# A change to a kernel

A Trainium2 kernel in Tile. Each change is traced through the code before it is run; then its result is given, and at the end why.

## The inputs

From the reference program:

~~~python
D_MODEL = 1024
BATCH = 1
SEQ = 512
DEPTH = 1
DEC_BATCH = 8
DEC_SEQ = 8
PAST_LEN = 4096
PAGE_SIZE = 128
N_HEADS_A = 8
HEAD_DK = 128
HEAD_DV = 128
D_QK = N_HEADS_A * HEAD_DK
D_VA = N_HEADS_A * HEAD_DV
D_CONV = 2 * D_QK + D_VA
CONV_W = 4
DELTA_CHUNK = 64
MLP_CHUNK = 128
N_GROUPS_B = 8
D_B = 1024
GROUP_DIM_B = D_B // N_GROUPS_B
D_FF = ((8 * D_MODEL // 3 + 255) // 256) * 256
SPLIT_POINTS = (D_CONV,
                D_CONV + D_VA,
                D_CONV + D_VA + N_HEADS_A,
                D_CONV + D_VA + 2 * N_HEADS_A,
                D_CONV + D_VA + 2 * N_HEADS_A + 2 * D_B)
D_IN = D_CONV + D_VA + 2 * N_HEADS_A + 2 * D_B + 2 * D_MODEL
kernel_name = "hybrid_gdn_chunkmlp_decoder_step"
_drawn_inputs = setup_inputs
def setup_inputs(seed: int = 0) -> dict:
    key = jax.random.key(seed)
    ks = jax.random.split(key, 24)
    f32 = jnp.float32
    def nrm(k, shape, scale):
        return jax.random.normal(k, shape, f32) * scale
    def gain(k, shape):
        return 1.0 + 0.05 * jax.random.normal(k, shape, f32)
    dt = jax.random.uniform(ks[8], (DEPTH, N_HEADS_A), f32, 0.001, 0.1)
    return {
        "x_prompt": nrm(ks[0], (BATCH, SEQ, D_MODEL), 1.0),
        "x_sample": nrm(ks[1], (DEC_BATCH, DEC_SEQ, D_MODEL), 1.0),
        "state_delta": nrm(ks[2], (DEPTH, DEC_BATCH, N_HEADS_A, HEAD_DK, HEAD_DV), 0.1),
        "state_conv": nrm(ks[3], (DEPTH, DEC_BATCH, CONV_W - 1, D_CONV), 1.0),
        "norm_pre_mix": gain(ks[4], (DEPTH, D_MODEL)),
        "w_in": nrm(ks[5], (DEPTH, D_MODEL, D_IN), D_MODEL ** -0.5),
        "conv_w": nrm(ks[6], (DEPTH, CONV_W, D_CONV), CONV_W ** -0.5),
        "a_log": jnp.log(jax.random.uniform(ks[7], (DEPTH, N_HEADS_A), f32, 1.0, 16.0)),
        "dt_bias": jnp.log(jnp.expm1(dt)),
        "delta_norm_w": gain(ks[9], (DEPTH, HEAD_DV)),
        "sgu_ln_w": gain(ks[10], (DEPTH, D_B)),
        "sgu_ln_b": nrm(ks[11], (DEPTH, D_B), 0.02),
        "w_spatial": nrm(ks[12], (DEPTH, N_GROUPS_B, MLP_CHUNK, MLP_CHUNK), MLP_CHUNK ** -0.5),
        "b_spatial": 1.0 + 0.1 * jax.random.normal(ks[13], (DEPTH, N_GROUPS_B, MLP_CHUNK), f32),
        "w_proj_a": nrm(ks[14], (DEPTH, D_VA, D_MODEL), D_VA ** -0.5),
        "w_proj_b": nrm(ks[15], (DEPTH, D_B, D_MODEL), D_B ** -0.5),
        "w_out": nrm(ks[16], (DEPTH, D_MODEL, D_MODEL), D_MODEL ** -0.5),
        "norm_post_mix": gain(ks[17], (DEPTH, D_MODEL)),
        "norm_pre_ffn": gain(ks[18], (DEPTH, D_MODEL)),
        "w_ffn_in": nrm(ks[19], (DEPTH, D_MODEL, 2 * D_FF), D_MODEL ** -0.5),
        "w_ffn_out": nrm(ks[20], (DEPTH, D_FF, D_MODEL), D_FF ** -0.5),
        "norm_post_ffn": gain(ks[21], (DEPTH, D_MODEL)),
    }
def setup_inputs(seed=0):
    import zlib
    import numpy as np
    out = dict(_drawn_inputs(seed))
    spreads = {}
    factors = {'sgu_ln_b': 2.835}
    for name, (base, spread) in spreads.items():
        noise = np.random.default_rng([zlib.crc32(name.encode()), seed]).standard_normal(out[name].shape)
        drawn = base * np.exp(spread * noise) if base else spread * noise
        out[name] = __import__('jax').numpy.asarray(drawn.astype(out[name].dtype))
    for name, factor in factors.items():
        out[name] = (out[name] * factor).astype(out[name].dtype)
    return out
~~~

## The kernel

This version passes the check below. Parts that the changes do not touch are left out, as marked.

~~~python
from contextlib import ExitStack
import concourse.bass as bass
import concourse.tile as tile
from concourse import mybir
F32 = mybir.dt.float32
F32R = mybir.dt.float32r
BF16 = mybir.dt.bfloat16
AF = mybir.ActivationFunctionType
ALU = mybir.AluOpType
P = 128
D = 1024
KT = 8
NS = 64
NP = 512
T = NS + NP
SPL = NS + 2 * P
HF = (slice(0, SPL), slice(SPL, T))
H = 8
DFF = 2816
FT = DFF // P
NB = 32
EPS = 1e-6
C_Q, C_K, C_V, C_Z, C_AB, C_U, C_VM, C_GA, C_GB = 0, 1024, 2048, 3072, 4096, 4112, 5136, 6160, 7184
CONSTS = ["ident", "mneg", "mneg_s", "seqm4", "ones", "triu", "triu_s", "ones_s", "tril_s", "seqm"]
LATE = CONSTS[1:4]
# ... lines 26 to 29 left out
    same = (s[:, None] // 8) == (s[None, :] // 8)
# ... lines 31 to 44 left out
    off, cols = {}, 0
# ... lines 46 to 53 left out
HOST_CONSTS, CONST_OFF = _host_consts()
KH = KT // 2
TH = T // 2
SH = NS // 2
A_HIGH, A_LOW, LEAD = 6, 4, 4
RATIO = (1, 3)
DT = (0, 1, 3)
FILL = {
# ... lines 62 to 71 left out
def tcol(t):
    return (0, NS) if t == 0 else (NS + P * (t - 1), P)
def build(tc, I, O):
    with ExitStack() as ctx:
        _build(ctx, tc, I, O)
def _build(ctx, tc, I, O):
    nc = tc.nc
    V, S, G, TE = nc.vector, nc.scalar, nc.gpsimd, nc.tensor
# ... lines 80 to 83 left out
    def pool(name, bufs, **kw):
        return tc.tile_pool(name=name, bufs=bufs, **kw)
    cst = ctx.enter_context(pool("cst", 1))
    wp = ctx.enter_context(pool("wp", 2))
    xk = ctx.enter_context(pool("xk", 2))
    evp = ctx.enter_context(pool("evp", 7))
# ... lines 90 to 94 left out
    def mmt():
        return mm.tile([P, 512], F32, name="mmps", tag="mmps")
    def bank():
        return pg.tile([P, 512], F32, name="bank", tag="bank")
    def ev(w=T):
        return evp.tile([P, 611], F32, name="ev", tag="ev")[:, :w]
    def tt(out, a, b, op):
        V.tensor_tensor(out=out, in0=a, in1=b, op=op)
    def stt(out, a, s, b, op0, op1):
        V.scalar_tensor_tensor(out=out, in0=a, scalar=s, in1=b, op0=op0, op1=op1)
    def ts(out, a, s1, op0, s2=None, op1=None):
        if op1 is None:
            V.tensor_scalar(out=out, in0=a, scalar1=s1, scalar2=None, op0=op0)
        else:
            V.tensor_scalar(out=out, in0=a, scalar1=s1, scalar2=s2, op0=op0, op1=op1)
    def act(out, a, f, scale=1.0, accum=None):
        return S.activation(out=out, in_=a, func=f, scale=scale, accum_out=accum)
    def rsqrt(out, a, eps, tmp, root=None):
        if eps is not None:
            ts(a, a, eps, ALU.add)
        act(out, a, AF.Sqrt)
        V.reciprocal(out=out, in_=out)
        stt(tmp, out, -0.5, out, ALU.mult, ALU.mult)
        tt(tmp, tmp, a, ALU.mult)
        stt(out, tmp, 1.5, out, ALU.add, ALU.mult)
        if root is not None:
            tt(root, out, a, ALU.mult)
    def rpow(out, a):
        G.tensor_tensor(out=out, in0=a, in1=mhalf[:a.shape[0]], op=ALU.pow)
    ident = cst.tile([P, P], F32, name="ident")
    warm = cst.tile([P, 1], F32, name="warm")
    V.memset(warm, 1.0)
    act(warm, warm, AF.Gelu)
    mhalf = cst.tile([P, 1], F32, name="mhalf")
    V.memset(mhalf, -0.5)
    co0, co1 = CONST_OFF["mneg"][0], CONST_OFF["ones"][0]
    con = gcp.tile([P, co1 - co0], F32, name="con")
    def c(n):
        o, (r, w) = CONST_OFF[n]
        return con[:r, o - co0:o - co0 + w] if n in LATE else con2[:r, o - co1:o - co1 + w]
# ... lines 135 to 137 left out
    npm = p0.tile([P, D], F32, name="npm", bufs=1)
    for t in range(5):
        _, n = tcol(t)
        xt0[t] = p0.tile([P, D], F32, name=f"xt{t}", tag="xt", bufs=5)
# ... lines 142 to 145 left out
    fcol = gcp.tile([P, 97], F32, name="fcol")
    def convc(tap, tile_i):
        return fcol[:, tap * 24 + tile_i:tap * 24 + tile_i + 1]
    dnw = fcol[:, 96:97]
    def norm_tile(src, n):
        e = ev(611)
        ss, junk = e[:, 608:611], e[:, :512].bitcast(BF16)
        for q, a in enumerate(src):
            act(junk[:n, :a.shape[1]], a[:n], AF.Square, scale=1.0 / 32.0, accum=ss[:n, 2 * q:2 * q + 1])
        if len(src) > 1:
            stt(ss[:n, 0:1], ss[:n, 0:1], EPS, ss[:n, 2:3], ALU.add, ALU.add)
        else:
            ts(ss[:n, 0:1], ss[:n, 0:1], EPS, ALU.add)
        rpow(ss[:n, 1:2], ss[:n, 0:1])
        return ss[:, 1:2]
    def split_fm(src, t, hi, lo):
        o, n = tcol(t)
        for q in range(2):
            ps = bank()
            pv = ps.rearrange("p (a b) -> p a b", b=P)[:, :, :n]
            for j in range(4):
                k = 4 * q + j
                TE.transpose(pv[:, j], src[q][:n, j * P:(j + 1) * P], ident[:n, :n])
            ks = slice(4 * q, 4 * q + 4)
            S.copy(out=hi[:, ks, o:o + n], in_=pv)
            tt(lo[:, ks, o:o + n], pv, hi[:, ks, o:o + n], ALU.subtract)
    def big(p, nm, tag):
        return p.tile([P, KT, T], F32R, name=nm, tag=tag)
    def fm_tiles(p, nm, tag):
        return big(p, nm + "h", tag), big(p, nm + "l", tag)
    def pack(dst, h_, l_):
        G.tensor_copy(dst[:, :NS], h_[:, :NS])
        G.tensor_copy(dst[:, NS:], l_[:, :NS])
    def fold(ps):
        tmp = ev(ps.shape[1])[:NS]
        S.copy(out=tmp, in_=ps[NS:])
        tt(ps[:NS], ps[:NS], tmp, ALU.add)
    def cols(a):
        return [a[:, k] for k in range(a.shape[1])]
    XH_, XL_ = fm_tiles(xk, "x", "xk")
    for t in range(5):
        _, n = tcol(t)
        r = norm_tile([xt0[t]], n)
        xs = p0.tile([P, D], F32, name="xs", tag="xs", bufs=4)
# ... lines 190 to 195 left out
    feat = p0.tile([P, P], F32, name="feat", bufs=1)
# ... lines 197 to 201 left out
    S.copy(out=fcol, in_=ps[:, 0:97])
    ph0.close()
    def wsplit(raw, hi, lo):
        S.copy(out=hi, in_=raw)
        tt(lo, raw, hi, ALU.subtract)
    def wunit(w, col, k0, nk, wq=None):
        raw = wp.tile([P, KT, P], F32, name="wraw", tag="wraw", bufs=2)
        ld(out=raw[:, :nk], in_=w[k0 * P:(k0 + nk) * P, col:col + P].rearrange("(k p) m -> p k m", p=P))
        hi = (wq or wp).tile([P, KT, P], F32R, name="whi", tag="whi")
        lo = (wq or wp).tile([P, KT, P], F32R, name="wlo", tag="wlo")
        wsplit(raw[:, :nk], hi[:, :nk], lo[:, :nk])
        return hi, lo
    def part(ps, hf, unit, k0, n, nk, hi, lo):
        wh, wl = unit
        for j in range(n):
            k = k0 + j
            for i, (a, b) in enumerate(((wh, hi), (wh, lo), (wl, hi))):
                TE.matmul(ps, lhsT=a[:, j, :], rhs=b[k][:, HF[hf]],
                          start=(k == 0 and i == 0), stop=(k == nk - 1 and i == 2))
    def half_ps(hf):
        return mmt()[:, :HF[hf].stop - HF[hf].start]
    def fm(w, col, hi, lo, evac, nk=KT):
        pss = [half_ps(0), half_ps(1)]
        for k0 in range(0, nk, KT):
            n = min(KT, nk - k0)
            unit = wunit(w, col, k0, n)
            for hf in range(2):
                part(pss[hf], hf, unit, k0, n, nk, hi, lo)
                if k0 + n == nk:
                    evac(hf, pss[hf], HF[hf])
    def units(w, col, nk, wq=None):
        for k0 in range(0, nk, KT):
            n = min(KT, nk - k0)
            yield wunit(w, col, k0, n, wq if k0 + KT <= nk else None), k0, n
    def fm_half(hf, us, hi, lo, evac, nk=KT):
        ps = half_ps(hf)
        for unit, k0, n in us:
            part(ps, hf, unit, k0, n, nk, hi, lo)
        evac(hf, ps, HF[hf])
    def split(src, hi, lo):
        S.copy(out=hi, in_=src)
        tt(lo, src, hi, ALU.subtract)
    gad = dr.tile([KT, P, T], F32, name="gad")
    pgd = dr.tile([KT, P, T], F32, name="pgd")
    def gate(col, dst, m, f=AF.Sigmoid):
        sg = ev()
        fm(w_in, col + m * P, xh, xl, lambda hf, ps, sl: act(sg[:, sl], ps, f))
        st(out=dst[m], in_=sg)
    ug, last = {}, {}
    def u_tile(g):
        ug[g] = ev()
        def evac(hf, ps, sl):
            last["u"] = act(ug[g][:, sl], ps, AF.Gelu)
        fm(w_in, C_U + g * P, xh, xl, evac)
# ... lines 256 to 260 left out
    con2 = gv.tile([P, HOST_CONSTS.shape[1] - co1], F32, name="con2")
    vtm = gv.tile([P, 5, D], F32, name="vtm")
    wst = gv.tile([P, 8, P], F32, name="wst")
    wbt = gv.tile([NS, 8, NS], F32, name="wbt")
    bsp = gv.tile([P, 8, P], F32, name="bsp")
    ab = gcp.tile([P, 5, 16], F32, name="ab")
    V.memset(ab[:, 0], 0.0)
    NV, CW = 1040, 348
    CH = ((0, 346), (346, 694), (694, 1040))
    pw = ExitStack()
    wv = pw.enter_context(pool("wv", 1))
    lnw = wv.tile([P, 2, D], F32, name="lnw")
    sx = [wv.tile([P, P], F32R, name=f"sx{k}") for k in range(KT)]
    def third(i):
        c0, c1 = CH[i]
        w, e = c1 - c0, min(c1, D)
        raw, hi, lo = (wv.tile([P, KT, CW], d, name=nm, tag=nm, bufs=2)
                       for d, nm in ((F32, "vraw"), (F32R, "vh"), (F32R, "vl")))
        for k0 in (0, 4):
            rows = slice(k0 * P, (k0 + 4) * P)
            ld(out=raw[:, k0:k0 + 4, :e - c0],
               in_=w_in[rows, C_VM + c0:C_VM + e].rearrange("(k p) m -> p k m", p=P))
            if c1 > D:
                ld(out=raw[:, k0:k0 + 4, e - c0:w], in_=w_in[rows, C_AB:C_AB + 16].rearrange("(k p) m -> p k m", p=P))
        return raw, hi, lo, w
    def third_split(raw, hi, lo, w):
        for k0 in (0, 4):
            ks = slice(k0, k0 + 4)
            wsplit(raw[:, ks, :w], hi[:, ks, :w], lo[:, ks, :w])
        return hi, lo
# ... lines 291 to 317 left out
    def v_norm(t, n):
        vt = vtm[:n, t]
        bs = wv.tile([P, 2, 6], F32, name="bs", tag="bs", bufs=2)
        mv = wv.tile([P, 4], F32, name="mv", tag="mv", bufs=2)
        for q in range(2):
            V.bn_stats(out=bs[:n, q], in_=vt[:, q * 512:(q + 1) * 512])
        V.bn_aggr(out=mv[:n, 0:2], in_=bs[:n])
# ... lines 325 to 339 left out
    w2 = third_split(*raw2)
# ... lines 341 to 344 left out
    wsn = wv.tile([P, 8, P], F32, name="wsn")
    st(out=wsn, in_=I["w_spatial"][0].rearrange("g i j -> i g j"))
    wbn = wv.tile([NS, 8, 8], F32, name="wbn")
    for s in range(8):
        st(out=wbn[s * 8:(s + 1) * 8], in_=I["w_spatial"][0, :, 0:8, 0:8].rearrange("g i j -> i g j"))
    wbe = wv.tile([NS, 8, NS], F32, name="wbe")
# ... lines 351 to 366 left out
    def okt(nm, dt=F32):
        return ok.tile([P, T], dt, name=nm, tag="ok")
    gat = gcp.tile([P, 12, 5, H], F32, name="gat")
    dtb = gcp.tile([P, 2, H], F32, name="dtb")
    ld(out=dtb[:, 0], in_=I["dt_bias"][0].partition_broadcast(P))
    ld(out=dtb[:, 1], in_=I["a_log"][0].partition_broadcast(P))
    EA = gcp.tile([P, 6, H], F32, name="ea")
    E1 = EA[:, 0:5]
    X, _, Z, Z2, GL, BETA, GC, EGN, EKD, SSK, SSQ, SSO = (gat[:, i] for i in range(12))
    gm_s = gcp.tile([NS, 8, H], F32, name="gm_s")
    EGL = gcp.tile([P, 4, H], F32, name="egl")
    EGS = gcp.tile([P, 8, H], F32, name="egs")
    gcd = dr.tile([H, T], F32, name="gcd")
    def gates_a():
        a_, b_ = ab[:, :, 0:H], ab[:, :, H:16]
        def bc5(x):
            return x.unsqueeze(1).broadcast_to([P, 5, H])
# ... lines 384 to 388 left out
        V.reciprocal(out=Z, in_=Z)
# ... lines 390 to 401 left out
        V.reciprocal(out=BETA, in_=BETA)
# ... lines 403 to 425 left out
    def gates_c():
        ps = bank()
        TE.transpose(ps[:40, 0:P], GC.rearrange("p t h -> p (t h)"), ident)
        gcT = ev(P)[:40]
        V.tensor_copy(gcT, ps[:40, 0:P])
        for t in range(5):
            o, n = tcol(t)
            st(out=gcd[:, o:o + n], in_=gcT[t * 8:(t + 1) * 8, :n])
# ... lines 434 to 442 left out
        pv = pm.rearrange("p (a b) -> p a b", b=P)
# ... lines 444 to 462 left out
        def evac(hf, ps, sl):
            S.copy(out=sg[:, sl], in_=ps)
# ... lines 465 to 468 left out
    HG = 4
    def dt_(shape, nm, bufs=1, dt=F32):
        return dp.tile(shape, dt, name=nm, tag=nm, bufs=bufs)
# ... lines 472 to 479 left out
    NM = 4 * HG
    XT = dt_([P, NM, P], "XT")
    XS = dt_([NS, HG, NS], "XS")
    XH = dt_([P, NM, NS], "XH")
    ZT = dt_([P, 4 * 160], "ZT")
# ... lines 485 to 487 left out
    def v4(a):
        return a.rearrange("p (a b) -> p a b", b=P)
    def ck(cc):
        return slice(NS + cc * P, NS + (cc + 1) * P)
    def jk():
        return dt_([P, P], "jk", 1, BF16)
# ... lines 494 to 499 left out
        def evac(hf, ps, sl):
            if hf == 0:
                S.copy(out=sv[:, :, 3:11], in_=ps[:, :NS].rearrange("p (s e) -> p s e", e=8))
                S.copy(out=pre[:, 3:SPL - NS + 3], in_=ps[:, NS:])
            else:
                S.copy(out=pre[:, SPL - NS + 3:515], in_=ps)
# ... lines 506 to 517 left out
    def conv_state(h0, part):
        ti = part * 8 + h0
        ps = bank()
        for j in range(HG):
            TE.transpose(ps[:27, j * P:(j + 1) * P], sct[:, ti + j], ident)
        csn = ev(512)[:27]
        S.copy(out=csn, in_=ps[:27])
        f0 = ti * P
        st(out=O["sc_p"][0, 0][:, f0:f0 + 512], in_=csn[0:3])
        st(out=O["sc_s"][0].rearrange("s r f -> (s r) f")[:, f0:f0 + 512], in_=csn[3:27])
    class Delta:
        pass
    def delta(h0):
        F = {}
# ... lines 532 to 534 left out
        L = Delta()
        def key_tiles():
            return [lambda hh=hh, p=p: qkv(h0, F, p, hh) for p in (1, 0) for hh in hs]
        def alloc():
            L.sm = sm = dt_([P, 13, 5, HG], "sm", 2)
            L.smf = sm.rearrange("p a t h -> p a (t h)")
            L.IRK, L.EQ = sm[:, 6], sm[:, 12]
            L.CC, L.SCL, L.TMP, L.TM2 = (sm[:, i] for i in (8, 9, 10, 11))
            L.at = dt_([P, NM, P], "at")
            L.ats = dt_([NS, HG, NS], "ats")
        def alloc2():
            L.KS = dt_([96, 2, HG, P], "KS", dt=F32R)
            L.vo = dt_([P, HG, P], "vo")
            L.Vps, L.oS = L.vo[:NS], L.vo[NS:P]
            L.ans = dt_([NS, HG, NS], "ans")
        def decay(hh):
            h = h0 + hh
            gcr = ev()
            st(out=gcr, in_=gcd[h].partition_broadcast(P))
            de = ev()
            stt(de[:NS, :NS], gcr[:NS, :NS], GC[:NS, 0, h:h + 1], c("mneg_s"), ALU.subtract, ALU.min)
            for cc in range(4):
                stt(de[:, ck(cc)], gcr[:, ck(cc)], GC[:, 1 + cc, h:h + 1], c("mneg"), ALU.subtract, ALU.min)
            act(de[:NS, :NS], de[:NS, :NS], AF.Exp)
            act(de[:, NS:], de[:, NS:], AF.Exp)
            return gcr, de
        def state_out(part):
            conv_state(h0, part)
# ... lines 563 to 578 left out
        def stack_k(ps, hh):
            for z in range(2):
                rows = slice(32 * z, 32 * z + 32)
                e = EKD[rows, 0, h0 + hh:h0 + hh + 1]
                for r in (0, 32):
                    act(L.KS[r:r + 32, z, hh], ps[rows], AF.Copy, scale=e)
                stt(L.KS[64:96, z, hh], ps[rows], e, L.KS[rows, z, hh], ALU.mult, ALU.subtract)
        def stack_w(w2, z):
            W3 = dt_([96, 2, P], "W3", dt=F32R)
            rows = slice(32 * z, 32 * z + 32)
            for r in (0, 64) if z == 0 else (0, 32, 64):
                S.copy(out=W3[r:r + 32], in_=w2[rows])
            tt(W3[32:64], w2[rows], W3[rows], ALU.subtract)
            return W3
        def prep_q(hh):
            h = h0 + hh
            sq = bank()
            TE.matmul(sq[NS:P, 0:P], lhsT=F[0, hh][:, :NS], rhs=ident, start=True, stop=True)
            tq = bank()
            for cc in range(4):
                TE.transpose(tq[:, cc * P:(cc + 1) * P], F[0, hh][:, ck(cc)], ident)
            act(jk()[NS:P], sq[NS:P, 0:P], AF.Square, accum=SSQ[NS:P, 0, h:h + 1])
            for cc in range(4):
                act(jk(), tq[:, cc * P:(cc + 1) * P], AF.Square, accum=SSQ[:, 1 + cc, h:h + 1])
        def norm_qk():
            V.tensor_copy(L.sm[:, 0], sel(SSK))
            V.tensor_copy(L.sm[:, 1], sel(SSQ))
            rsqrt(L.smf[:, 2:4], L.smf[:, 0:2], EPS, L.smf[:, 4:6], L.smf[:, 6:8])
            tt(L.CC, L.sm[:, 2], L.sm[:, 2], ALU.mult)
            tt(L.CC, L.CC, sel(BETA), ALU.mult)
            ts(L.EQ, L.sm[:, 1], EPS * P, ALU.mult)
# ... lines 610 to 633 left out
        def elim():
            at, ats = L.at, L.ats
            NE = NM * 4 + 2 * HG
            d1 = dr.tile([NE, NB, NB], F32, name=f"d1_{h0}")
            d2 = dr.tile([2, NE, NB, NB], F32, name=f"d2_{h0}")
# ... lines 639 to 710 left out
        def val_tiles():
            return [lambda hh=hh: val(hh) for hh in hs]
        def val(hh):
            qkv(h0, F, 2, hh)
            ps = bank()
            TE.transpose(ps[:NS, 0:P], F[2, hh][:, :NS], ident)
            ts(L.Vps[:, hh], ps[:NS, 0:P], L.IRK[:NS, 0, hh:hh + 1], ALU.mult)
            tv = bank()
            for cc in range(4):
                TE.transpose(tv[:, cc * P:(cc + 1) * P], F[2, hh][:, ck(cc)], ident)
            Vp[hh] = dt_([P, 4, P], "Vp", HG)
            tt(Vp[hh], v4(tv), L.IRK[:, 1:5, hh:hh + 1].broadcast_to([P, 4, P]), ALU.mult)
            if hh == HG - 1:
                conv_state(h0, 2)
# ... lines 725 to 772 left out
        def scan():
            CC = L.CC
            St = {q: dt_([P, 2, P], "St", 2) for q in range(2)}
            for cc in range(4):
                for q in range(2):
# ... lines 778 to 784 left out
                    else:
# ... lines 786 to 788 left out
                        R = dt_([P, 2, P], "R", 2)
# ... lines 790 to 848 left out
    def ztile(h):
        zs[h] = sg = ev()
        fm(w_in, C_Z + h * P, xh, xl, lambda hf, ps, sl: act(sg[:, sl], ps, AF.Silu))
    def zmul(h):
        sg = zs[h]
        for sl in HF:
            tt(sg[:, sl], sg[:, sl], oF[h][:, sl], ALU.mult)
        oah[h], oal[h] = okt(f"oah{h}", F32R), okt(f"oal{h}", F32R)
        split(sg, oah[h], oal[h])
    def gate_b_late(m):
        pbt = ev()
        ld(out=pbt, in_=pgd[m])
        sg = ev()
        def evac(hf, ps, sl):
            act(sg[:, sl], ps, AF.Sigmoid)
            tt(sg[:, sl], sg[:, sl], pbt[:, sl], ALU.mult)
        fm(w_in, C_GB + m * P, xh, xl, evac)
        st(out=pgd[m], in_=sg)
# ... lines 867 to 888 left out
    def keys2(d):
        d.alloc2()
        for hh in range(HG):
            d.prep_k(hh, False, True)
            d.gram(hh, False, True)
            yield
    def par(a, b, na=1, nb=1):
        a, b = iter(a), iter(b)
        live = [True, True]
        while any(live):
            for i, (g, n) in enumerate(((a, na), (b, nb))):
                for _ in range(n):
                    if live[i]:
                        try:
                            next(g)
                            yield
                        except StopIteration:
                            live[i] = False
    def both(d):
        a, b = d.scan(), chain(d.sample(0), d.sample(1))
        for _ in range(10):
            next(a, None)
            yield
            next(b, None)
            yield
    def chain(*gens):
        for g in gens:
            yield from g
    pa, pw_ = {}, {}
    def pa_start(m, hf):
        if m not in pw_:
            ga, pb_ = ev(), ev()
            ld(out=ga, in_=gad[m])
            ld(out=pb_, in_=pgd[m])
            act(ga, ga, AF.Sigmoid)
            pw_[m] = wunit(I["w_proj_a"][0], m * P, 0, KT), ga, pb_
        pa[m, hf] = half_ps(hf)
        part(pa[m, hf], hf, pw_[m][0], 0, HG, KT, oah, oal)
    def pa_finish(m, hf):
        unit, ga, pb_ = pw_[m]
        ps, sl = pa[m, hf], HF[hf]
        part(ps, hf, [w[:, HG:] for w in unit], HG, HG, KT, oah, oal)
        tt(ga[:, sl], ps, ga[:, sl], ALU.mult)
        tt(ga[:, sl], ga[:, sl], pb_[:, sl], ALU.add)
        split(ga[:, sl], mh[m][:, sl], ml[m][:, sl])
# ... lines 934 to 936 left out
    for kind, steps in FILL.items():
# ... lines 938 to 944 left out
    for n, _ in enumerate(main):
# ... lines 946 to 951 left out
    MH_, ML_ = fm_tiles(xk, "m", "xk")
# ... lines 953 to 958 left out
        for hf in range(2):
# ... lines 960 to 964 left out
    B1H, B1L = (hk.tile([P, KT, TH], F32R, name=nm) for nm in ("b1h", "b1l"))
    B2H, B2L = (hk.tile([P, KH, TH], F32R, name=nm) for nm in ("b2h", "b2l"))
    x1p = ctx.enter_context(pool("x1p", 1, side="right"))
    x1 = x1p.tile([P, 5, D], F32, name="x1")
# ... lines 969 to 972 left out
    for q in range(2):
        e = ev(4 * P).bitcast(F32R).rearrange("p (k m) -> p k m", m=P)
        S.copy(out=e[:, :, :NS], in_=MH_[:, 4 * q:4 * q + 4, :NS])
        V.tensor_copy(e[:, :, NS:], ML_[:, 4 * q:4 * q + 4, :NS])
        sm_ += cols(e)
    hf = f0.tile([P, KT * (TH + SH)], F32, name="hf", tag="xa").rearrange("p (k c) -> p k c", k=KT)
    np_ = f0.tile([P, 4 * T], F32, name="np_", tag="xb")
# ... lines 980 to 982 left out
    for k in range(KT):
        raw = wp.tile([P, KT, P], F32, name="wraw", tag="wraw", bufs=2).rearrange("p k m -> p (k m)")
        ld(out=raw, in_=I["w_out"][0, k * P:(k + 1) * P])
        hi = wop.tile([P, D], F32R, name=f"oh{k}")
        lo = wop.tile([P, D], F32R, name=f"ol{k}")
        wsplit(raw, hi, lo)
        woh.append(hi)
        wol.append(lo)
    for t in range(5):
        ld(out=x1[:tcol(t)[1], t], in_=x_s if t == 0 else x_p[(t - 1) * P:t * P])
    st(out=npf, in_=I["norm_pre_ffn"][0].partition_broadcast(P))
    def tq(src, i):
        return src[:, KH * (i % 2):KH * (i % 2 + 1), TH * (i // 2):TH * (i // 2 + 1)]
    TQH, TQL = [tq(MH_, i) for i in range(4)], [tq(ML_, i) for i in range(4)]
    C_OF = {1: SH, 3: SH, 2: SH + P, 4: SH + P}
    class Sums:
        def __init__(self, b12, b22, cs, n):
            self.b, self.cs, self.n = (hf[:, 0:KH, cs], b12, hf[:, KH:, cs], b22), cs, n
        def two(self):
            b11, b12, b21, b22 = self.b
            self.t = [ev(KH * self.n).rearrange("p (a b) -> p a b", b=self.n) for _ in range(2)]
            tt(self.t[0], b12, b11, ALU.subtract)
            tt(self.t[1], b22, self.t[0], ALU.subtract)
        def late(self):
            b11, b12, b21, b22 = self.b
            G.tensor_tensor(out=b11, in0=self.t[1], in1=b11, op=ALU.subtract)
            G.tensor_tensor(out=b21, in0=b21, in1=self.t[1], op=ALU.subtract)
        def split(self, i):
            src, hi, lo = ((self.t[0], TQH[0], TQL[0]), (self.t[1], TQH[1], TQL[1]), (self.b[0], TQH[2], TQL[2]),
                           (self.b[2], TQH[3], TQL[3]), (self.b[3], B2H, B2L))[i]
            split(src, hi[:, :, self.cs], lo[:, :, self.cs])
    def wo_half(t, q, ps, ks=range(KT)):
        o, n = tcol(t)
        terms = [(sm_, woh), (sm_, wol)] if t == 0 else [(mh, woh), (mh, wol), (ml, woh)]
        for k in ks:
            for i, (a, b) in enumerate(terms):
                TE.matmul(ps[q], lhsT=a[k] if t == 0 else a[k][:, o:o + P], rhs=b[k][:, q * 512:(q + 1) * 512],
                          start=(k == 0 and i == 0), stop=(k == KT - 1 and i == len(terms) - 1))
    class Tile_:
        def __init__(self, t, ps):
            self.t, self.n, self.ps = t, tcol(t)[1], ps
            self.y = []
        def half(self, q):
            n, ps = self.n, self.ps[q]
            if self.t == 0:
                fold(ps)
            if q == 0:
                self.e = ev(611)
                self.ss = self.e[:n, 605:611]
            act(self.e[:n, :256].bitcast(BF16), ps[:n], AF.Square, scale=1.0 / 32.0, accum=self.ss[:, q:q + 1])
            self.y.append(ev(512)[:n])
            tt(self.y[q], ps[:n], npx[:n, q * 512:(q + 1) * 512], ALU.mult)
        def stat1(self):
            ss = self.ss
            stt(ss[:, 0:1], ss[:, 0:1], EPS, ss[:, 1:2], ALU.add, ALU.add)
            rpow(ss[:, 2:3], ss[:, 0:1])
        def resid(self):
            n, x = self.n, x1[:self.n, self.t]
            for q in range(2):
                qs = slice(q * 512, (q + 1) * 512)
                stt(x[:, qs], self.y[q], self.ss[:, 2:3], x[:, qs], ALU.mult, ALU.add)
            act(self.e[:n, :512].bitcast(BF16), x, AF.Square, scale=1.0 / 32.0, accum=self.ss[:, 3:4])
        def stat2(self):
            ss = self.ss
            ts(ss[:, 3:4], ss[:, 3:4], EPS, ALU.add)
            rpow(ss[:, 4:5], ss[:, 3:4])
        def scale(self):
            n = self.n
            for q in range(2):
                qs = slice(q * 512, (q + 1) * 512)
                stt(self.y[q], x1[:n, self.t, qs], self.ss[:, 4:5], npf[:n, qs], ALU.mult, ALU.mult)
        def turn(self, new):
            n = self.n
            self.pv = []
            for q in range(2):
                self.pv.append(new().rearrange("p (a b) -> p a b", b=P)[:, :, :n])
                for j in range(4):
                    TE.transpose(self.pv[q][:, j], self.y[q][:, j * P:(j + 1) * P], ident[:n, :n])
        def left(self):
            c0, w = (0, SH) if self.t == 0 else (C_OF[self.t], P)
            for q in range(2):
                ks, pv = slice(KH * q, KH * q + KH), self.pv[q]
                split(pv[:, :, :w], B1H[:, ks, c0:c0 + w], B1L[:, ks, c0:c0 + w])
                S.copy(out=hf[:, ks, c0:c0 + w], in_=pv[:, :, :w])
                if self.t == 0:
                    S.copy(out=hf[:, ks, TH:], in_=pv[:, :, w:])
    wfi = I["w_ffn_in"][0]
    def raw_load(raw, col):
        ld(out=raw, in_=wfi[:, col:col + P].rearrange("(k p) m -> p k m", p=P))
        return raw
    def raw_gate(m):
        return raw_load(wp.tile([P, KT, P], F32, name="wraw", tag="wraw", bufs=2), m * P)
    def raw_up(m):
        return raw_load(fw.tile([P, KT, P], F32, name="wup", tag="wup", bufs=2), DFF + m * P)
    def two(p, nm, shape, bufs):
        return [p.tile(shape, F32R, name=nm + x, tag=nm + x, bufs=bufs) for x in ("hi", "lo")]
    def pair_first(rg):
        g1 = two(wp, "w", [P, KT, P], 2)
        wsplit(rg, *g1)
        return [[g[:, :KH] for g in g1], [g[:, KH:] for g in g1]]
    def pair_sums(rg, ru, slow=False):
        def sub(out, a, b, op=ALU.subtract, g=slow):
            (G if g else V).tensor_tensor(out=out, in0=a, in1=b, op=op)
        a22 = two(fw, "w22", [P, KH, P], 2)
        S.copy(out=a22[0], in_=ru[:, KH:])
        sub(a22[1], ru[:, KH:], a22[0])
        sub(ru[:, KH:], ru[:, :KH], ru[:, KH:], ALU.add)
        sub(ru[:, :KH], rg[:, :KH], ru[:, :KH], g=True)
        sub(rg[:, :KH], ru[:, KH:], rg[:, :KH])
        sub(rg[:, KH:], rg[:, KH:], rg[:, :KH])
        return a22
    def half_split(raw):
        g = two(fw, "w2", [P, KT, P], 2)
        wsplit(raw, *g)
        return g
    BQ = [(B1H[:, :KH], B1L[:, :KH]), (B1H[:, KH:], B1L[:, KH:]), (TQH[1], TQL[1]), (TQH[0], TQL[0]),
          (TQH[2], TQL[2]), (B2H, B2L), (TQH[3], TQL[3])]
    def prod(ps, w, b, first):
        for j in range(KH):
            for i, (x, y) in enumerate(((0, 0), (0, 1), (1, 0))):
                TE.matmul(ps, lhsT=w[x][:, j], rhs=b[y][:, j], start=(first and j == 0 and i == 0),
                          stop=(j == KH - 1 and i == 2), skip_group_check=not first)
    L_, R_ = slice(0, TH), slice(TH, T)
    GROUPS = {4: (f0, "xa", range(4)), 8: (f0, "xb", range(4)), 12: (None, "ad0", range(2)), 14: (None, "ad1", range(2))}
    def group(nm, d, k):
        p, tag, r = GROUPS[k]
        w = KT * (TH + SH) if tag == "xa" else len(r) * T
        a = (p or fp).tile([P, w], d, name=f"{nm}{tag}", tag=tag)
        return [a[:, i * T:(i + 1) * T] for i in r]
    class Pair:
        def __init__(self, m, rg):
            self.m, self.rg, self.g = m, rg, av[m]
        def banks(self, kind=""):
            if self.m < LEAD:
                return (bank if kind in "pe" else mmt)()[:, :TH]
            return (mmt if self.m % 2 == 0 else bank)()[:, :TH]
        def first(self):
            self.w = pair_first(self.rg)
        def rest(self, slow=False):
            ru = raw_up(self.m)
            a22 = pair_sums(self.rg, ru, slow)
            g2 = half_split(self.rg)
            g3 = half_split(ru)
            self.set_rest(a22, g2, g3)
        def set_rest(self, a22, g2, g3):
            self.w += [[g[:, :KH] for g in g2], [g[:, KH:] for g in g3], [g[:, :KH] for g in g3],
                       [g[:, KH:] for g in g2], a22]
        def lead(self):
            self.p, self.q = self.banks("p"), self.banks("q")
            prod(self.p, self.w[0], BQ[0], True)
            S.copy(out=self.g[:, L_], in_=self.p)
            prod(self.q, self.w[1], BQ[1], True)
        def lead_out(self):
            tt(self.g[:, L_], self.q, self.g[:, L_], ALU.add)
            act(self.g[:, L_], self.g[:, L_], AF.Silu)
        def step(self, i):
            w, b = self.w[i], BQ[i]
            if i == 0:
                self.p = self.banks("p")
                prod(self.p, w, b, True)
                S.copy(out=self.g[:, L_], in_=self.p)
            if i == 1:
                self.q = self.banks("q")
                prod(self.q, w, b, True)
                self.lead_out()
            if i == 2:
                prod(self.p, w, b, False)
                self.as_ = ev()
                S.copy(out=self.as_[:, R_], in_=self.p)
            if i == 3:
                self.e = self.banks("e")
                prod(self.e, w, b, True)
                self.eu = ev()
                S.copy(out=self.eu[:, L_], in_=self.e)
            if i == 4:
                prod(self.p, w, b, False)
                tt(self.eu[:, R_], self.p, self.eu[:, L_], ALU.add)
            if i == 5:
                prod(self.e, w, b, False)
                tt(self.g[:, R_], self.e, self.as_[:, R_], ALU.add)
                act(self.g[:, R_], self.g[:, R_], AF.Silu)
            if i == 6:
                prod(self.p, w, b, False)
                tt(av[self.m][:, L_], self.p, self.g[:, L_], ALU.mult)
                tt(av[self.m][:, R_], self.eu[:, R_], self.g[:, R_], ALU.mult)
    prs = {}
    def begin(m):
        if m < FT and m not in prs:
            prs[m] = Pair(m, raw_gate(m))
            prs[m].first()
    pss = {t: [mmt(), bank()] for t in (1,)}
    for k in range(KT):
        for q in range(2):
            wo_half(1, q, pss[1], [k])
    T_ = {1: Tile_(1, pss[1])}
    rg = [raw_gate(0), raw_gate(1)]
    act(warm, warm, AF.Silu)
    ET = mybir.EngineType
    order = tc.manual_schedule(engines={ET.PE, ET.Activation, ET.DVE, ET.Pool})
    order.__enter__()
    def tile_mm(t):
        T_[t] = Tile_(t, [mmt(), bank()])
        return T_[t].ps
    def norm1(t):
        T_[t].half(0)
        T_[t].half(1)
        T_[t].stat1()
    def norm2(t):
        T_[t].resid()
        T_[t].stat2()
        T_[t].scale()
    ps = tile_mm(0)
    wo_half(0, 0, ps)
    wo_half(0, 1, ps)
    norm1(1)
    norm2(1)
    ps = tile_mm(2)
    wo_half(2, 0, ps)
    T_[1].turn(bank)
    norm1(0)
    T_[1].left()
    T_[0].resid()
    T_[0].stat2()
    firsts = [pair_first(rg[0])]
    T_[0].scale()
    wo_half(2, 1, ps)
    ps = tile_mm(3)
    wo_half(3, 0, ps)
    T_[0].turn(bank)
    norm1(2)
    T_[0].left()
    norm2(2)
    firsts.append(pair_first(rg[1]))
    wo_half(3, 1, ps)
    ps = tile_mm(4)
    wo_half(4, 0, ps, range(KH))
    T_[2].turn(bank)
    wo_half(4, 0, ps, range(KH, KT))
    T_[3].half(0)
    T_[3].half(1)
    T_[3].stat1()
    T_[2].left()
    norm2(3)
    wo_half(4, 1, ps)
    T_[4].half(0)
    wo.close()
    fp = ctx.enter_context(pool("fp", 1, side="right", reuse_waits="tile"))
    dbl = [fp.tile([P, 2 * T], F32, name=f"ad{i}", tag=f"ad{i}") for i in range(2)]
    av = [fp.tile([P, T], F32, name=f"av{k}") if not 4 <= k < 16 else None for k in range(FT)]
    fwc = ExitStack()
    fw = fwc.enter_context(pool("fw", 1, reuse_waits="tile"))
    for m in range(4):
        raw = rg[m] if m < 2 else raw_load(dbl[m - 2][:, :KT * P].rearrange("p (k m) -> p k m", m=P), m * P)
        prs[m] = Pair(m, raw)
        if m < 2:
            prs[m].w = firsts[m]
    ru = raw_up(0)
    t4 = T_[4]
    t4.half(1)
    t4.stat1()
    prs[0].lead()
    T_[3].turn(mmt)
    t4.resid()
    prs[1].lead()
    prs[0].lead_out()
    t4.stat2()
    prs[2].first()
    s3 = Sums(*T_[3].pv, slice(C_OF[3], C_OF[3] + P), P)
    s3.two()
    t4.scale()
    a22 = pair_sums(rg[0], ru, True)
    prs[1].lead_out()
    s3.split(4)
    p, q = prs[2].banks("p"), prs[2].banks("q")
    prs[2].p, prs[2].q = p, q
    prod(p, prs[2].w[0], BQ[0], True)
    S.copy(out=prs[2].g[:, L_], in_=p)
    t4.turn(mmt)
    prod(q, prs[2].w[1], BQ[1], True)
    prs[3].first()
    s3.split(1)
    s4 = Sums(*t4.pv, slice(C_OF[4], C_OF[4] + P), P)
    s4.two()
    s4.split(1)
    s0 = Sums(hf[:, :KH, TH:], hf[:, KH:, TH:], slice(0, SH), SH)
    s0.two()
    s0.split(1)
    s3.late()
    s0.late()
    s4.late()
    prs[2].lead_out()
    prs[3].lead()
    g2 = half_split(rg[0])
    prs[3].lead_out()
    for x in (s0, s3, s4):
        x.split(0)
    g3 = half_split(ru)
    prs[0].set_rest(a22, g2, g3)
    for i in (2, 4, 3):
        for x in (s3, s0, s4):
            if (x, i) != (s3, 4):
                x.split(i)
    order.__exit__(None, None, None)
    for k in (4, 8, 12, 14):
        av[k:k + len(GROUPS[k][2])] = group("av", F32, k)
    def run(m):
        now, nxt = prs[m], prs.get(m + 1)
        now.step(2)
        if m >= LEAD - 1 and nxt:
            nxt.step(0)
        now.step(3)
        if nxt:
            nxt.rest()
        now.step(4)
        if m >= LEAD - 1 and nxt:
            nxt.step(1)
        now.step(5)
        begin(m + 2)
        now.step(6)
    for m in range(FT):
        run(m)
    fwc.close()
    hkc.close()
    gt = ctx.enter_context(pool("gt", 1, reuse_waits="tile"))
    ah, al = [None] * A_HIGH, [None] * FT
    for k in range(A_HIGH):
        ah[k] = gt.tile([P, T], F32R, name=f"ah{k}")
        if k < A_LOW:
            al[k] = gt.tile([P, T], F32R, name=f"al{k}")
    sa = cols(gt.tile([P, FT, P], F32R, name="sa"))
    ah += cols(big(xk, "ahx", "xk")) + cols(big(xk, "ahy", "xk"))
    pc = {0: SH, 1: SH + P, 2: TH + SH, 3: TH + SH + P}
    def a_split(k):
        if k in (8, 12, 16, 18):
            al[k:k + len(GROUPS[k - A_LOW][2])] = group("al", F32R, k - A_LOW)
        elif k >= A_LOW and al[k] is None:
            al[k] = fp.tile([P, T], F32R, name=f"al{k}", tag=f"av{k - A_LOW}")
        split(av[k], ah[k], al[k])
        for b0, src in ((0, ah[k]), (NS, al[k])):
            G.tensor_copy(sa[k][:, b0:b0 + NS].rearrange("p (h c) -> p h c", h=2),
                          src.rearrange("p (h c) -> p h c", h=2)[:, :, :SH])
    wy = ctx.enter_context(pool("wy", 2))
    wfo = I["w_ffn_out"][0]
    ytm = gt.tile([P, 5, 512], F32, name="ytm")
    nfx = [ev(512), ev(512)]
    for q in range(2):
        st(out=nfx[q], in_=I["norm_post_ffn"][0][q * 512:(q + 1) * 512].partition_broadcast(P))
    ssy = gt.tile([P, 5, 4], F32, name="ssy")
    NU = FT // 2
    LAST = 4
    ORDER = (1, 2, 3, 4, 0)
    def wpair(q, u):
        src = wfo[2 * u * P:2 * (u + 1) * P, q * 512:(q + 1) * 512].rearrange("(a p) c -> p a c", p=P)
        wq = wy if q == 1 and NU - LAST <= u < NU - LAST + 2 else wp
        raw, hi, lo = (p.tile([P, KT, P], d, name=nm, tag=nm).rearrange("p k m -> p (k m)").rearrange("p (a c) -> p a c", a=2)
                       for p, d, nm in ((wp, F32, "wraw"), (wq, F32R, "whi"), (wq, F32R, "wlo")))
        ld(out=raw, in_=src)
        wsplit(raw, hi, lo)
        return hi, lo
    def y_part(t, ps, u, unit):
        o = pc.get(t - 1)
        terms = [(sa, 0), (sa, 1)] if t == 0 else [(ah, 0), (ah, 1), (al, 0)]
        for a_ in range(2):
            k = 2 * u + a_
            for i, (x, w) in enumerate(terms):
                TE.matmul(ps, lhsT=x[k] if t == 0 else x[k][:, o:o + P], rhs=unit[w][:, a_],
                          start=(k == 0 and i == 0), stop=(k == FT - 1 and i == len(terms) - 1))
# ... lines 1350 to 1380 left out
        rest = [(u, wpair(q, u)) for u in range(n0, NU)]
# ... lines 1382 to 1385 left out
_INS = ["x_prompt", "x_sample", "state_delta", "state_conv", "norm_pre_mix", "w_in", "conv_w", "a_log", "dt_bias",
        "delta_norm_w", "sgu_ln_w", "sgu_ln_b", "w_spatial", "b_spatial", "w_proj_a", "w_proj_b", "w_out",
        "norm_post_mix", "norm_pre_ffn", "w_ffn_in", "w_ffn_out", "norm_post_ffn"]
_OUTS = {"y_p": (1, 512, 1024), "y_s": (8, 8, 1024), "sd_p": (1, 1, 8, 128, 128), "sc_p": (1, 1, 3, 3072),
         "cv_p": (1, 1, 128, 1024), "sd_s": (1, 8, 8, 128, 128), "sc_s": (1, 8, 3, 3072), "cv_s": (1, 8, 8, 1024)}
def kernel(**inputs):
# ... lines 1392 to 1395 left out
    arrays, I, O = {}, {}, {}
# ... lines 1397 to 1399 left out
    for name, a in arrays.items():
        I[name] = nc.dram_tensor(name, a.shape, mybir.dt.from_np(a.dtype), kind="ExternalInput").ap()
    for name, shape in _OUTS.items():
        O[name] = nc.dram_tensor("out_" + name, shape, F32, kind="ExternalOutput").ap()
# ... lines 1404 to 1408 left out
~~~

## The check

Each version is built for the chip and then run in the instruction-level simulator with its race detector on. The run must end, and the outputs must be finite and agree with the reference within bounds. A version can fail by a data race, a semaphore race, a deadlock, NaN or inf, wrong values, a read of memory that it has not written, or a refusal by the build. The simulator fills memory that was never written with NaN and refuses most reads of bytes that still belong to an earlier tile. Tile gives a tile its slot at its first write; tiles of one tag take their slots in the order in which the code first writes them, while other ready work may be reordered; a deadlock over slots is found when the kernel is built.

## Change 1, to the kernel above

~~~diff
--- before.py
+++ after.py
@@ -998,15 +998,12 @@
     class Sums:
         def __init__(self, b12, b22, cs, n):
             self.b, self.cs, self.n = (hf[:, 0:KH, cs], b12, hf[:, KH:, cs], b22), cs, n
-        def two(self):
+        def one(self, i):
             b11, b12, b21, b22 = self.b
-            self.t = [ev(KH * self.n).rearrange("p (a b) -> p a b", b=self.n) for _ in range(2)]
-            tt(self.t[0], b12, b11, ALU.subtract)
-            tt(self.t[1], b22, self.t[0], ALU.subtract)
-        def late(self):
-            b11, b12, b21, b22 = self.b
-            G.tensor_tensor(out=b11, in0=self.t[1], in1=b11, op=ALU.subtract)
-            G.tensor_tensor(out=b21, in0=b21, in1=self.t[1], op=ALU.subtract)
+            if i == 0:
+                self.t = [ev(KH * self.n).rearrange("p (a b) -> p a b", b=self.n) for _ in range(2)]
+            out, x, y = ((self.t[0], b12, b11), (self.t[1], b22, self.t[0]), (b11, self.t[1], b11), (b21, b21, self.t[1]))[i]
+            tt(out, x, y, ALU.subtract)
         def split(self, i):
             src, hi, lo = ((self.t[0], TQH[0], TQL[0]), (self.t[1], TQH[1], TQL[1]), (self.b[0], TQH[2], TQL[2]),
                            (self.b[2], TQH[3], TQL[3]), (self.b[3], B2H, B2L))[i]
@@ -1055,7 +1052,7 @@
             n = self.n
             self.pv = []
             for q in range(2):
-                self.pv.append(new().rearrange("p (a b) -> p a b", b=P)[:, :, :n])
+                self.pv.append((new if callable(new) else next(new))().rearrange("p (a b) -> p a b", b=P)[:, :, :n])
                 for j in range(4):
                     TE.transpose(self.pv[q][:, j], self.y[q][:, j * P:(j + 1) * P], ident[:n, :n])
         def left(self):
@@ -1080,19 +1077,8 @@
         g1 = two(wp, "w", [P, KT, P], 2)
         wsplit(rg, *g1)
         return [[g[:, :KH] for g in g1], [g[:, KH:] for g in g1]]
-    def pair_sums(rg, ru, slow=False):
-        def sub(out, a, b, op=ALU.subtract, g=slow):
-            (G if g else V).tensor_tensor(out=out, in0=a, in1=b, op=op)
-        a22 = two(fw, "w22", [P, KH, P], 2)
-        S.copy(out=a22[0], in_=ru[:, KH:])
-        sub(a22[1], ru[:, KH:], a22[0])
-        sub(ru[:, KH:], ru[:, :KH], ru[:, KH:], ALU.add)
-        sub(ru[:, :KH], rg[:, :KH], ru[:, :KH], g=True)
-        sub(rg[:, :KH], ru[:, KH:], rg[:, :KH])
-        sub(rg[:, KH:], rg[:, KH:], rg[:, :KH])
-        return a22
-    def half_split(raw):
-        g = two(fw, "w2", [P, KT, P], 2)
+    def split_of(nm, raw, n):
+        g = two(fw, nm, [P, n, P], 2)
         wsplit(raw, *g)
         return g
     BQ = [(B1H[:, :KH], B1L[:, :KH]), (B1H[:, KH:], B1L[:, KH:]), (TQH[1], TQL[1]), (TQH[0], TQL[0]),
@@ -1111,29 +1097,55 @@
         return [a[:, i * T:(i + 1) * T] for i in r]
     class Pair:
         def __init__(self, m, rg):
-            self.m, self.rg, self.g = m, rg, av[m]
+            self.m, self.rg = m, rg
+            self.g = av[m] if av else None
         def banks(self, kind=""):
             if self.m < LEAD:
-                return (bank if kind in "pe" else mmt)()[:, :TH]
+                return (bank if kind == "p" or kind == "e" and self.m else mmt)()[:, :TH]
             return (mmt if self.m % 2 == 0 else bank)()[:, :TH]
         def first(self):
-            self.w = pair_first(self.rg)
-        def rest(self, slow=False):
-            ru = raw_up(self.m)
-            a22 = pair_sums(self.rg, ru, slow)
-            g2 = half_split(self.rg)
-            g3 = half_split(ru)
-            self.set_rest(a22, g2, g3)
-        def set_rest(self, a22, g2, g3):
-            self.w += [[g[:, :KH] for g in g2], [g[:, KH:] for g in g3], [g[:, :KH] for g in g3],
-                       [g[:, KH:] for g in g2], a22]
+            self.first_hi()
+            self.first_lo()
+        def first_hi(self):
+            self.g1 = two(wp, "w", [P, KT, P], 2)
+            S.copy(out=self.g1[0], in_=self.rg)
+        def first_lo(self):
+            tt(self.g1[1], self.rg, self.g1[0], ALU.subtract)
+            self.w = [[g[:, :KH] for g in self.g1], [g[:, KH:] for g in self.g1]] + [None] * 5
+        def sums(self):
+            ru, rg = raw_up(self.m) if self.m else ru0, self.rg
+            self.s1 = ev(KH * P).rearrange("p (k m) -> p k m", m=P)
+            tt(self.s1, ru[:, :KH], ru[:, KH:], ALU.add)
+            tt(ru[:, :KH], rg[:, :KH], ru[:, :KH], ALU.subtract)
+            tt(rg[:, :KH], self.s1, rg[:, :KH], ALU.subtract)
+            self.ru = ru
+        def sum4(self):
+            tt(self.rg[:, KH:], self.rg[:, KH:], self.rg[:, :KH], ALU.subtract)
+        def split1(self):
+            self.w[3] = split_of("w22", self.s1, KH)
+        def split2(self):
+            g2 = split_of("w2", self.rg, KT)
+            self.w[2], self.w[5] = [g[:, :KH] for g in g2], [g[:, KH:] for g in g2]
+        def split3(self):
+            g3 = split_of("w2", self.ru, KT)
+            self.w[4], self.w[6] = [g[:, :KH] for g in g3], [g[:, KH:] for g in g3]
+        def rest(self):
+            self.sums()
+            self.sum4()
+            self.split2()
+            self.split1()
+            self.split3()
         def lead(self):
             self.p, self.q = self.banks("p"), self.banks("q")
             prod(self.p, self.w[0], BQ[0], True)
             S.copy(out=self.g[:, L_], in_=self.p)
             prod(self.q, self.w[1], BQ[1], True)
         def lead_out(self):
+            self.lead_add()
+            self.lead_act()
+        def lead_add(self):
             tt(self.g[:, L_], self.q, self.g[:, L_], ALU.add)
+        def lead_act(self):
             act(self.g[:, L_], self.g[:, L_], AF.Silu)
         def step(self, i):
             w, b = self.w[i], BQ[i]
@@ -1165,7 +1177,7 @@
                 prod(self.p, w, b, False)
                 tt(av[self.m][:, L_], self.p, self.g[:, L_], ALU.mult)
                 tt(av[self.m][:, R_], self.eu[:, R_], self.g[:, R_], ALU.mult)
-    prs = {}
+    prs, av = {}, []
     def begin(m):
         if m < FT and m not in prs:
             prs[m] = Pair(m, raw_gate(m))
@@ -1176,7 +1188,6 @@
             wo_half(1, q, pss[1], [k])
     T_ = {1: Tile_(1, pss[1])}
     rg = [raw_gate(0), raw_gate(1)]
-    act(warm, warm, AF.Silu)
     ET = mybir.EngineType
     order = tc.manual_schedule(engines={ET.PE, ET.Activation, ET.DVE, ET.Pool})
     order.__enter__()
@@ -1192,6 +1203,7 @@
         T_[t].stat2()
         T_[t].scale()
     ps = tile_mm(0)
+    act(warm, warm, AF.Silu)
     wo_half(0, 0, ps)
     wo_half(0, 1, ps)
     norm1(1)
@@ -1203,7 +1215,8 @@
     T_[1].left()
     T_[0].resid()
     T_[0].stat2()
-    firsts = [pair_first(rg[0])]
+    prs[0] = Pair(0, rg[0])
+    prs[0].first()
     T_[0].scale()
     wo_half(2, 1, ps)
     ps = tile_mm(3)
@@ -1212,7 +1225,8 @@
     norm1(2)
     T_[0].left()
     norm2(2)
-    firsts.append(pair_first(rg[1]))
+    prs[1] = Pair(1, rg[1])
+    prs[1].first()
     wo_half(3, 1, ps)
     ps = tile_mm(4)
     wo_half(4, 0, ps, range(KH))
@@ -1228,60 +1242,94 @@
     wo.close()
     fp = ctx.enter_context(pool("fp", 1, side="right", reuse_waits="tile"))
     dbl = [fp.tile([P, 2 * T], F32, name=f"ad{i}", tag=f"ad{i}") for i in range(2)]
-    av = [fp.tile([P, T], F32, name=f"av{k}") if not 4 <= k < 16 else None for k in range(FT)]
+    av += [fp.tile([P, T], F32, name=f"av{k}") if not 4 <= k < 16 else None for k in range(FT)]
     fwc = ExitStack()
     fw = fwc.enter_context(pool("fw", 1, reuse_waits="tile"))
-    for m in range(4):
-        raw = rg[m] if m < 2 else raw_load(dbl[m - 2][:, :KT * P].rearrange("p (k m) -> p k m", m=P), m * P)
-        prs[m] = Pair(m, raw)
-        if m < 2:
-            prs[m].w = firsts[m]
-    ru = raw_up(0)
+    for m in (0, 1):
+        prs[m].g = av[m]
+    for m in (2, 3):
+        prs[m] = Pair(m, raw_load(dbl[m - 2][:, :KT * P].rearrange("p (k m) -> p k m", m=P), m * P))
+    ru0 = raw_up(0)
+    p0_, p1_, p2_, p3_ = (prs[m] for m in range(4))
     t4 = T_[4]
     t4.half(1)
     t4.stat1()
-    prs[0].lead()
+    p0_.lead()
     T_[3].turn(mmt)
+    s3 = Sums(*T_[3].pv, slice(C_OF[3], C_OF[3] + P), P)
+    p2_.first_hi()
     t4.resid()
-    prs[1].lead()
-    prs[0].lead_out()
+    p0_.lead_add()
+    p1_.lead()
+    s3.one(0)
+    p2_.first_lo()
     t4.stat2()
-    prs[2].first()
-    s3 = Sums(*T_[3].pv, slice(C_OF[3], C_OF[3] + P), P)
-    s3.two()
+    s3.one(1)
     t4.scale()
-    a22 = pair_sums(rg[0], ru, True)
-    prs[1].lead_out()
+    p2_.p, p3_.p = bank()[:, :TH], bank()[:, :TH]
+    p2_.q = mmt()[:, :TH]
+    prod(p2_.p, p2_.w[0], BQ[0], True)
+    S.copy(out=p2_.g[:, L_], in_=p2_.p)
+    t4.turn(iter((bank, mmt)))
+    prod(p2_.q, p2_.w[1], BQ[1], True)
+    s4 = Sums(*t4.pv, slice(C_OF[4], C_OF[4] + P), P)
+    s0 = Sums(hf[:, :KH, TH:], hf[:, KH:, TH:], slice(0, SH), SH)
     s3.split(4)
-    p, q = prs[2].banks("p"), prs[2].banks("q")
-    prs[2].p, prs[2].q = p, q
-    prod(p, prs[2].w[0], BQ[0], True)
-    S.copy(out=prs[2].g[:, L_], in_=p)
-    t4.turn(mmt)
-    prod(q, prs[2].w[1], BQ[1], True)
-    prs[3].first()
+    p1_.lead_add()
+    p3_.first()
+    s4.one(0)
+    s4.one(1)
     s3.split(1)
-    s4 = Sums(*t4.pv, slice(C_OF[4], C_OF[4] + P), P)
-    s4.two()
     s4.split(1)
-    s0 = Sums(hf[:, :KH, TH:], hf[:, KH:, TH:], slice(0, SH), SH)
-    s0.two()
+    p2_.lead_add()
+    s0.one(0)
+    s0.one(1)
     s0.split(1)
-    s3.late()
-    s0.late()
-    s4.late()
-    prs[2].lead_out()
-    prs[3].lead()
-    g2 = half_split(rg[0])
-    prs[3].lead_out()
+    p3_.q = mmt()[:, :TH]
+    prod(p3_.p, p3_.w[0], BQ[0], True)
+    S.copy(out=p3_.g[:, L_], in_=p3_.p)
+    prod(p3_.q, p3_.w[1], BQ[1], True)
+    p0_.sums()
+    p0_.w[2] = split_of("w22", p0_.rg[:, :KH], KH)
+    p0_.lead_act()
+    p1_.lead_act()
+    p0_.step(2)
+    p3_.lead_add()
     for x in (s0, s3, s4):
         x.split(0)
-    g3 = half_split(ru)
-    prs[0].set_rest(a22, g2, g3)
-    for i in (2, 4, 3):
-        for x in (s3, s0, s4):
-            if (x, i) != (s3, 4):
-                x.split(i)
+    p0_.split1()
+    p0_.step(3)
+    p2_.lead_act()
+    p3_.lead_act()
+    for x in (s0, s3, s4):
+        x.one(2)
+        x.split(2)
+    p0_.split3()
+    p0_.step(4)
+    s0.split(4)
+    s4.split(4)
+    p0_.sum4()
+    p0_.w[5] = [g[:, KH:] for g in split_of("w2", p0_.rg, KT)]
+    p0_.step(5)
+    for x in (s0, s3, s4):
+        x.one(3)
+        x.split(3)
+    p1_.sums()
+    p1_.sum4()
+    p0_.step(6)
+    p1_.split2()
+    p1_.split1()
+    p1_.split3()
+    p1_.step(2)
+    p1_.step(3)
+    p2_.sums()
+    p2_.sum4()
+    p1_.step(4)
+    p1_.step(5)
+    p2_.split2()
+    p1_.step(6)
+    p2_.split1()
+    p2_.split3()
     order.__exit__(None, None, None)
     for k in (4, 8, 12, 14):
         av[k:k + len(GROUPS[k][2])] = group("av", F32, k)
@@ -1299,7 +1347,7 @@
         now.step(5)
         begin(m + 2)
         now.step(6)
-    for m in range(FT):
+    for m in range(2, FT):
         run(m)
     fwc.close()
     hkc.close()
~~~

### Trace

1. The diff, hunk by hunk.
 - `Sums`: `two` and `late` become `one(i)`. Two `ev` tiles are still made per `Sums`, and the two late subtractions move from Pool to DVE.
 - `turn`: `new` may now be an iterator that gives one allocator per q.
 - `pair_sums` and `half_split` go; `split_of` takes over tags `w22` and `w2`, bufs 2.
 - `Pair`: `g` may start as None; `banks` sends kind "e" of pair 0 to `mmt`; `first` and `lead_out` are divided; `rest` becomes `sums`, `sum4`, `split1..3`. `sums` takes a new `ev` tile, `s1`.
 - `prs, av = {}, []`, later `av +=`; the Silu on `warm` moves inside the manual order; `firsts` goes.
 - The tail of the manual order is rewritten: `p2_.p`, `p3_.p`, `p2_.q`, `p3_.q` are taken by hand, and all steps of pairs 0 and 1 move inside the order.
 - The main loop starts at m = 2.

2. New names. `av` is `[]` when `Pair(0, rg[0])` and `Pair(1, rg[1])` are built, so `g` is None. `for m in (0, 1): prs[m].g = av[m]` fills it before `p0_.lead()`, the first use. `av +=` extends the list in place inside the same function, so `Pair.step` sees the entries. `ru0 = raw_up(0)` is bound before `p0_.sums()`. In `sums`, `raw_up(self.m) if self.m else ru0` takes `ru0` only for pair 0. These close.

3. Is the algebra of the weights kept? Previously the seven entries after `set_rest` were g1 low, g1 high, g2 low, g3 high, g3 low, g2 high, a22. There, g3 high was `ru[:KH] + ru[KH:]` and a22 was the original `ru[KH:]`. Now `s1` holds that sum and goes to `w[3]`. `ru[:, :KH] = rg - ru` goes to `w[4]`, and the untouched `ru[:, KH:]` goes to `w[6]`. `rg[:, :KH] = s1 - rg` goes to `w[2]`, and `rg[:, KH:]` after `sum4` goes to `w[5]`. The sequence agrees.
 For pair 0, `w[2]` is split from `rg[:, :KH]` after `sums`, and `w[5]` after `sum4`. `one` for i = 2 and 3 is `t1 - b11` and `b21 - t1`, as in `late`. No value is altered.

4. Do the B quarters exist when they are multiplied? `p0_.step(2)` reads `TQH[1]`, written by `s3.split(1)`, `s4.split(1)` and `s0.split(1)`, all earlier. Step 3 follows the three `split(0)`, step 4 the three `split(2)`. Step 5 reads B2, completed by `s3.split(4)`, `s0.split(4)` and `s4.split(4)`. Step 6 follows the three `split(3)`. Every read has its writer in front of it.

5. Weight tags. `w22` has 2 slots: pair 0's `w[2]` and `w[3]`. Pair 1's `split1` comes after `p0_.step(2)`, which ends `w[2]`. `w2` has 2 slots: `split3` of pair 0 and the pair made for `w[5]`. `p1_.split2()` comes after `p0_.step(6)`, and `w[4]`, `w[5]`, `w[6]` have been used by then. `p1_.split3()` takes the slot of the other tile, ended likewise. These close.

6. PSUM `bank` order: `p0.p`, `p1.p`, `p2.p`, then `t4`'s q = 0 bank, then `p3.p`. `p3_.p` is named before `t4.turn`, but its slot comes at its first write, in `prod(p3_.p, ...)`. The `t4` bank is `b12` of `s4`, read only by `s4.one(0)`, which stands before that product. The fifth bank can therefore take the slot back even if there are only four. The buffer counts of `mm` and `pg` stand in lines left out, so no total is formed for `mmt`.

7. Operands moved to DVE: `one(0)` has a PSUM `b12` and an SBUF `b11`; `one(1)` has a PSUM `b22` and an SBUF `t[0]`. Each has one PSUM tensor input, and the Trainium skill's PSUM page allows at most one for a VectorE instruction. `one(2)` and `one(3)` are SBUF only. Legal.

8. The `ev` tag. `evp = ctx.enter_context(pool("evp", 7))`, and `ev` always uses tag "ev" with no own `bufs`, so seven slots. The question is whether the new `s1` and the earlier `as_` and `eu` still fit.
 At `t4.half(1)` the live tiles are `T_[3]`'s two y tiles, `t4`'s `e` and `t4`'s two y tiles: 5. `T_[3]`'s `e` ended in `norm2(3)`.
 `T_[3].turn(mmt)` ends the two y tiles: 3 remain.
 `s3.one(0)` writes `s3.t[0]`: 4. `s3.one(1)` writes `s3.t[1]`: 5.
 `t4.scale()` ends `e`: 4. `t4.turn(...)` ends both y tiles: 2.
 `s4.one(0)` and `s4.one(1)`: 4. `s0.one(0)` and `s0.one(1)`: 6.
 `p0_.sums()` writes `self.s1 = ev(KH * P)`: 7, every slot taken.

9. Next is `p0_.step(2)`: `prod(self.p, w, b, False)`, `self.as_ = ev()`, `S.copy(out=self.as_[:, R_], in_=self.p)`. This is an eighth tile, first written on Activation. Which of the seven has had its last reader by then?
 - `s3.t[0]`, `s4.t[0]`, `s0.t[0]`: read by `x.split(0)`, in the loop after `p0_.step(2)`.
 - `s3.t[1]`, `s4.t[1]`, `s0.t[1]`: `split(1)` has passed, but `x.one(2)` and `x.one(3)` still read them, later still.
 - `s1`: read by `p0_.split1()`, after that loop.
 None has ended. The two calls between `sums` and `step(2)`, `split_of("w22", p0_.rg[:, :KH], KH)` and the two `lead_act`, read no `ev` tile.

10. Could the readers run first? All this stands between `order.__enter__()` and `order.__exit__` of `tc.manual_schedule(engines={ET.PE, ET.Activation, ET.DVE, ET.Pool})`, which by its use here keeps those engines in written order. `split` begins with `S.copy(out=hi, in_=src)`, also on Activation, behind the `as_` copy. `split1` likewise begins with a copy on Activation through `wsplit`. `x.one(2)` and `x.one(3)` run on DVE, and `one(3)` is the last read of any `t[1]`. But it stands on the DVE queue behind the subtractions of `split(0)`, which need their Activation copies. The Trainium skill's PSUM page gives the ScalarE queue as strict FIFO, so once issued the copies cannot pass one another either.
 Hence `as_` waits for a slot, each slot waits for an instruction behind `as_`, and the cycle is closed.

11. Did the earlier version meet the same count? Its six `t` tiles were the most after `t4.turn`, because `pair_sums` wrote in place with no `ev` tile. `run(0)`, with its `as_`, stood after the order had ended, when every `Sums` tile was finished. The clash comes from `s1` together with `step(2)` standing before the `split(0)` loop. Had `s1` not been there, `as_` would have been the seventh, and `eu` in `p0_.step(3)` would come after the `split(0)` loop.

12. Remaining places. `for m in range(2, FT)`: `run(2)` calls `prs[3].rest()`, and `begin(4)` starts pair 4. Pairs 0 and 1 have had all their steps 2 to 6 inside the order, and pairs 2 and 3 had their products 0 and 1. Pair 2 has its `w` complete from `p2_.sums` to `p2_.split3`. Nothing is skipped.

13. Weighing: values, coverage, operand legality and the weight tags all close. The `ev` tag needs eight live tiles of seven at `p0_.step(2)`, on every schedule that keeps the written order of Activation and DVE. The remaining uncertainty is only how strictly `manual_schedule` holds that order. The forecast is a deadlock over slots, found while the kernel is built.

Verdict before the run: it deadlocks (chance of passing: 8 in 100).

### Result

The version deadlocked.

~~~text
DeadlockException: Deadlock detected!
Tile wraw_8920 (needed by I-8921, InstDMACopy from kernel.py::1068) is waiting for a slot of tag 'wraw' (without tag= or offset=, a tile's tag is its name) of pool 'wp' (bufs=2); all of that tag's slots are held by wraw_8091, wraw_8093.
Tile wup_8780 (needed by I-8781, InstDMACopy from kernel.py::1068) is waiting for a slot of tag 'wup' (without tag= or offset=, a tile's tag is its name) of pool 'fw' (bufs=2); all of that tag's slots are held by wup_8435, wup_8718.
Tile ev_8630 (needed by I-8631, InstTensorCopy from kernel.py::1163) is waiting for a slot of tag 'ev' (without tag= or offset=, a tile's tag is its name) of pool 'evp' (bufs=7); all of that tag's slots are held by ev_8513, ev_8514, ev_8567, ev_8568, ev_8576, ev_8577, ev_8608.
If the tiles on a line above must be live at the same time, raise bufs= for their tag or give some of them another tag.
  line 1452, in kernel: with tile.TileContext(nc, schedule_with_timeline_sim=True) as tc:
~~~

## Trying a fix

Step 9 found it: `ev_8630`, needed by I-8631, is the `as_` of `p0_.step(2)`, and the seven holders from `ev_8513` to `ev_8608` are the six `Sums` tiles and `s1`. Putting the `split(0)` loop first frees three slots; the `wup` and `wraw` lines report later tiles.

~~~diff
--- before.py
+++ after.py
@@ -1294,8 +1294,8 @@
     p0_.lead_act()
     p1_.lead_act()
+    for x in (s0, s3, s4):
+        x.split(0)
     p0_.step(2)
     p3_.lead_add()
-    for x in (s0, s3, s4):
-        x.split(0)
     p0_.split1()
     p0_.step(3)
~~~

After the three `split(0)` calls four `ev` tiles live, so `as_` is the fifth; `split1` ends `s1` before `eu`, and the count never exceeds five in the rest of the order. `split(0)` reads only finished tiles and feeds step 3, so no new cycle arises. The `wup`, `w22` and `w2` slots close in written order. The left-out buffer counts of `mm` and `pg` remain the chief risk, with a hidden PSUM wait possible. Chance of passing: 84 in 100.

The patched version passed the check.

The pass confirms that freeing the three `t[0]` tiles first lets `as_` get its slot, and that no hidden PSUM wait followed; the patched version was not run on a chip. The patch cures the fault and keeps every part of the change. It gives up the chance to queue the `as_` copy and `p3_.lead_add()` ahead of the `split(0)` work. No second place needs mending.

## Why change 1 failed

The rule is Tile's: a slot returns only after its tile's last use. When all slots of a tag are taken, a first write therefore needs some holder whose last use does not itself wait for that write. Here each holder's last use waits, through the written order of Activation, for the `as_` copy. Before the change, `pair_sums` wrote in place and took no "ev" tile, and `run(0)` with its `as_` stood after `order.__exit__`, so the six sums tiles never met `as_` within the order.

On a chip. The build stops while the instructions are being ordered, so no program exists and nothing reaches a chip.

The trace in hindsight. The forecast was right, and steps 8 to 10 decided it; recounted, the live numbers in step 8 hold.

Step 7 is false in part: "`one(0)` has a PSUM `b12`" and "`one(1)` has a PSUM `b22`" hold for `s3` and `s4`, but `s0` is built from `hf[:, :KH, TH:]` and `hf[:, KH:, TH:]`, which are SBUF. It also lists `one(0)` and `one(1)` as moved to DVE, but `two` already ran both there through `tt`; of the `Sums` subtractions only those of `late` moved. Its conclusion stands. Step 9 speaks of "two calls" between `sums` and `step(2)`, but there are three, one `split_of` and two `lead_act`; none of them reads an `ev` tile, so its point stands.

Step 10 inferred from use alone that `manual_schedule` keeps the written order; the deadlock, and the pass once the loop was moved, fit that. Step 6 left `mm` and `pg` uncounted because their lines are left out; the message names no PSUM tag, and the patched version passes with the PSUM tiles first written in the same order.

To carry over. When a change adds a temporary to a shared tag and moves work earlier inside a manually ordered region, count the live tiles at each new first write against the pool's slots. Where all slots are taken, check that some holder's last use can finish without waiting for that write, directly or through the kept order of an engine.
